# A change to a kernel

A Trainium2 kernel in raw Bass. Each change is traced through the code before it is run; then its result is given, and at the end why.

## The inputs

From the reference program:

~~~python
D_MODEL = 1024
BATCH = 1
SEQ = 256
DEPTH = 1
CHUNK = 64
Q_BLOCK = 128
HEAD_DIM = 64
D_MIX = D_MODEL
SB_HEADS = 8
SB_WIDTH = SB_HEADS * HEAD_DIM
RW_WIDTH = D_MIX - SB_WIDTH
RW_HEADS = RW_WIDTH // HEAD_DIM
DECAY_LORA = 64
AAA_LORA = 64
GATE_LORA = 128
RW_PROJ = 3 * RW_WIDTH + DECAY_LORA + AAA_LORA + GATE_LORA
PROJ_WIDTH = 3 * SB_WIDTH + RW_PROJ
D_FF = 2816
FFN_HALF = 0.5
RMS_EPS = 1e-6
LNX_EPS = 64e-5
GRID_W = 64
CTX_LEN = 256
A_HEADS = 8
A_KV_HEADS = 2
A_GROUPS = A_HEADS // A_KV_HEADS
B_HEADS = 8
B_KV_HEADS = 2
B_GROUPS = B_HEADS // B_KV_HEADS
WINDOW = 128
BLOCK = 128
ROPE_THETA = 10000.0
CONV_WIDTH = 3
LN_EPS = 1e-5
QK_EPS = 1e-6
N_MOD = 6
DEEPNORM_ALPHA = (2.0 * DEPTH) ** 0.25
DEEPNORM_BETA = (8.0 * DEPTH) ** -0.25
OFF_QA = 0
OFF_KA = OFF_QA + A_HEADS * HEAD_DIM
OFF_VA = OFF_KA + A_KV_HEADS * HEAD_DIM
OFF_QB = OFF_VA + A_KV_HEADS * HEAD_DIM
OFF_KB = OFF_QB + B_HEADS * HEAD_DIM
OFF_VB = OFF_KB + B_KV_HEADS * HEAD_DIM
def setup_inputs(seed=0):
    out = dict(first_inputs(seed))
    for name, value in second_inputs(seed + 1).items():
        if name != "x":
            out[name + "_2"] = value
    return out
def setup_inputs(seed=0):
    import zlib
    import numpy as np
    out = dict(_drawn_inputs(seed))
    spreads = {}
    factors = {'sb_q_norm': 4.313,
     'sb_k_norm': 4.529,
     'rw_w2': 6.397,
     'rw_a0': 4.218,
     'rw_k_k': 5.569,
     'rw_k_a': 3.489,
     'rw_ln_w': 4.018,
     'rw_ln_b': 8.0,
     'norm_ffn2': 3.541,
     'ctx_2': 8.0,
     'c_ctx_2': 5.106,
     'b_mod_2': 6.092,
     'b_in_2': 8.0,
     'attn_sink_2': 8.0,
     'q_norm_g_2': 8.0,
     'k_norm_g_2': 8.0,
     'w_branch_b_2': 3.617,
     'ln1_b_2': 2.872,
     'conv_b_2': 8.0,
     'ln2_b_2': 2.851}
    for name, (base, spread) in spreads.items():
        noise = np.random.default_rng([zlib.crc32(name.encode()), seed]).standard_normal(out[name].shape)
        drawn = base * np.exp(spread * noise) if base else spread * noise
        out[name] = jnp.asarray(drawn.astype(out[name].dtype))
    for name, factor in factors.items():
        out[name] = (out[name] * factor).astype(out[name].dtype)
    return out
~~~

## The kernel

This version passes the check below. Parts that the changes do not touch are left out, as marked.

~~~python
from contextlib import ExitStack
import concourse.bass as bass
from concourse import mybir
F32 = mybir.dt.float32
F32R = mybir.dt.float32r
BF16 = mybir.dt.bfloat16
ALU = mybir.AluOpType
ACT = mybir.ActivationFunctionType
ds = bass.ds
P = 128
SEQ = 256
TB = SEQ // P
D = 1024
KT = D // P
HALF = D // 2
D_FF = 2816
PAIRS = D_FF // (2 * P)
SLAB = 2048
RING = 3
N_FFN = 3 * PAIRS
N_WIN, N_MOD, N_OUT, N_CTX, N_WIN2, N_BRANCH = 13, 9, 4, 2, 14, 4
B_FFN1 = 0
B_WIN = B_FFN1 + N_FFN
B_MOD = B_WIN + N_WIN
B_OUT1 = B_MOD + N_MOD
B_CTX = B_OUT1 + N_OUT
B_FFN2 = B_CTX + N_CTX
B_WIN2 = B_FFN2 + N_FFN
B_BRANCH = B_WIN2 + N_WIN2
B_OUT2 = B_BRANCH + N_BRANCH
B_FFN3 = B_OUT2 + N_OUT
N_SLABS = B_FFN3 + N_FFN
N_SIDE = 6 * D // 256 - N_MOD
S_FFN1, S_WIN = B_FFN1, B_WIN
S_OUT1, S_CTX, S_FFN2, S_WIN2, S_BRANCH, S_OUT2, S_FFN3 = (
    b - N_MOD for b in (B_OUT1, B_CTX, B_FFN2, B_WIN2, B_BRANCH, B_OUT2, B_FFN3))
N_SPLIT = N_SLABS - N_MOD
RMS_EPS = 1e-6
LN_EPS = 1e-5
LNX_EPS = 64e-5
DECAY_SCALE = 0.6065306597126334
DEEPNORM_ALPHA = 2.0 ** 0.25
HEAD = 64
SCALE = HEAD ** -0.5
NEG = -1.0e30
LEAD = 1
ACTS, VECS, PARTS = 9, 12, 5
POOL_STEPS = 5
MOD_TILES = 2 * N_MOD
V = {}
# ... lines 51 to 57 stand in the diff
C_ALL = {"ident": (0, 128), "ones": (128, 128), "heads": (256, 64), "spread": (320, 512)}
N_ALL = 832
C_MIX = {"mask2": (0, 256), "lower": (256, 128), "same16": (384, 128), "only32": (512, 128), "only64": (640, 128),
         "suffix": (768, 128), "minus": (896, 128), "sbmask": (1024, 384), "sbneg": (1408, 384),
         "block": (1792, 128), "mean": (1920, 128), "chunk": (2048, 256)}
N_MIX = 2304
C_ATT = {"cos": (0, 256), "sin": (256, 256), "rot": (512, 128), "band": (640, 256)}
N_ATT = 896
N_ROW = 4 * D + 256 + 8
def build_block(nc, slabs, mods, x, ctx_t, vecs, c_all, c_mix, c_att, lora, rows, out):
    stack = ExitStack()
    with stack:
        def sb(name, shape, dt=F32, where=stack):
            return where.enter_context(nc.sbuf_tensor(name, shape, dt))
        def sem(name):
            return stack.enter_context(nc.semaphore(name))
        stage = sb("stage", [P, RING, SLAB])
        X = sb("x_res", [P, TB, D])
        HF = sb("h_full", [P, KT, SEQ])
        VEC = sb("vec", [P, N_VEC])
        CA = sb("c_all_sb", [P, N_ALL])
# ... lines 79 to 84 stand in the diff
        MODP = sb("mod_p", [P, 48, 2])
        ident = CA[:, 0:128]
        ones = CA[:, 128:256]
        def spread(j):
            return CA[0:16, 320 + j * 128:448 + j * 128]
        def heads(j):
            return CA[:, 256 + 16 * j:272 + 16 * j]
        w_mix = ExitStack()
        ANV = sb("anv", [P, TB, 8, 128], where=w_mix)
        BTOK = sb("b_tok", [P, TB, 512], where=w_mix)
        KTOK = sb("k_tok", [P, TB, 512], where=w_mix)
        VTOK = sb("v_tok", [P, TB, 512], where=w_mix)
        NR = sb("n_r", [P, 16, 256], where=w_mix)
        MB = sb("m_b", [P, 16, 256], where=w_mix)
        AU = sb("a_u", [P, TB, 8, 128], where=w_mix)
        RT = sb("r_t", [P, 4, SEQ], where=w_mix)
        w_mix.close()
        WHI = sb("w_hi", [P, RING, SLAB], F32R)
        WLO = sb("w_lo", [P, RING, SLAB], F32R)
        HHI = sb("h_hi", [P, KT, SEQ], F32R)
        HLO = sb("h_lo", [P, KT, SEQ], F32R)
        a_mix = ExitStack()
        U = sb("u", [P, 22, SEQ], where=a_mix)
        SBV = sb("sb_v", [P, TB, 512], where=a_mix)
        early = ExitStack()
        EA = sb("e_a", [P, 4, SEQ], where=early)
        ER = sb("e_r", [P, 4, SEQ], where=early)
        EI = sb("e_i", [P, 4, SEQ], where=early)
        AA = sb("aa", [P, 4, SEQ], where=early)
        KK = sb("kk", [P, 4, SEQ], where=early)
# ... lines 115 to 164 left out
        CX = sb("ctx_f", [P, KT, SEQ], where=ffn)
        CHI = sb("ctx_hi", [P, KT, SEQ], F32R, where=ffn)
        CLO = sb("ctx_lo", [P, KT, SEQ], F32R, where=ffn)
# ... lines 168 to 182 left out
        MF = sb("m_f", [P, KT, SEQ], where=att)
        MHI = sb("m_hi", [P, KT, SEQ], F32R, where=att)
        MLO = sb("m_lo", [P, KT, SEQ], F32R, where=att)
# ... lines 186 to 206 left out
        x_new = sem("x_new")
# ... lines 208 to 259 left out
        row_loaded = sem("row_loaded")
# ... lines 261 to 289 left out
        ln_normed = sem("ln_normed")
# ... lines 291 to 302 left out
        def vcol(name, j=0):
            return VEC[:, V[name] + j:V[name] + j + 1]
# ... lines 305 to 309 left out
        def _(sp):
            sp.dma_start(X[:, :, :], x.rearrange("t p n -> p t n")).then_inc(x_loaded, 16)
            sp.dma_start(VEC[:, :], vecs).then_inc(vec_loaded, 16)
# ... lines 313 to 326 left out
            sp.wait_ge(x_new, 20)
# ... lines 328 to 330 left out
        def _(pool):
# ... lines 332 to 335 left out
            def side(slot, i, acc):
                done = i * (RING * POOL_STEPS) + slot * POOL_STEPS
                pool.wait_ge(side_loaded[slot], i * 16 + 16)
                by = SC[:, :, 0:1].broadcast_to([P, KT, 256])
                w = MST[:, slot, :].rearrange("p (k n) -> p k n", k=KT)
                pool.tensor_tensor(w, w, by, ALU.mult).then_inc(side_step, 1)
                for n in range(1, POOL_STEPS - 1):
                    half = SLAB >> n
                    pool.wait_ge(side_step, done + n)
                    pool.tensor_tensor(MST[:, slot, 0:half], MST[:, slot, 0:half], MST[:, slot, half:2 * half], ALU.add)\
# ... lines 346 to 360 left out
            pool.wait_ge(x_new, 16)
            with pool.Fori(0, 6) as i:
                for par in range(2):
                    if par:
                        pool.wait_ge(hidden_done, LEAD + i * 2 + 2 * PAIRS)
                    else:
                        pool.wait_ge(hidden_done, LEAD + i * 2 + (2 * PAIRS - 1))
                    pool.tensor_copy(CW[:, par, :], VEC[:, ds(i * 32 + (V["conv"] + 16 * par), 16)]).then_inc(taps_ready, 1)
        @block.tensor
        def _(pe):
            def mm(out_ap, lhs, rhs, start):
                return pe.matmul(out_ap, lhs, rhs, start=start, stop=True, skip_group_check=True)
            def three(out_ap, w_hi, w_lo, h_high, h_low, first, swap=False):
                ins = None
                for n, (w, h) in enumerate(((w_hi, h_high), (w_hi, h_low), (w_lo, h_high))):
# ... lines 376 to 378 left out
            def columns(slot, c, out_ap, hi, lo):
                for k in range(KT):
# ... lines 381 to 384 left out
            def turn_x(src):
                for k in range(KT):
# ... lines 387 to 409 left out
            def ffn_products(q, turn, b):
# ... lines 411 to 414 left out
                with pe.Fori(0, PAIRS // 2) as i:
                    for par in range(1, 3):
                        p = i * 2 + par
                        pe.wait_ge(hidden_done, LEAD + i * 2 + (PAIRS * q + par - 1))
                        gate_up(b - 1, p, par % 2)
                        pe.wait_ge(hid_lo, i * 2 + (PAIRS * q + par))
                        pe.wait_ge(lo_ready, i * 6 + (b + 3 * par + 2))
                        down(slot_of(b + 1), 1 - par % 2)
                pe.wait_ge(hid_lo, PAIRS * q + PAIRS)
# ... lines 424 to 431 left out
            pe.wait_ge(hidden_done, LEAD + PAIRS)
# ... lines 433 to 496 left out
            def mod_slabs(first, n):
                for i in range(first, first + n):
                    slot = (B_MOD + i) % RING
                    pe.wait_ge(stage_ready[slot], 16 * ((B_MOD + i) // RING + 1))
                    for c in range(2):
                        for k in range(KT):
# ... lines 503 to 587 left out
            def unit_stage(n, lane, half):
                blk, g = half, lane
                b0, b1, b2 = 3 * lane, 3 * lane + 1, 3 * lane + 2
# ... lines 591 to 610 left out
                if n == 1:
# ... lines 612 to 615 left out
                    for i in range(4):
# ... lines 617 to 619 left out
                        to = PS[:, b2, o:o + 128] if i < 2 else PS[:, 6, 256 * lane + o:256 * lane + o + 128]
# ... lines 621 to 626 left out
                elif n == 3:
# ... lines 628 to 630 left out
                    ins = four(b2, lambda i: NR[:, 8 * half + 4 * lane + i, 0:128],
                               lambda i: VTOK[:, blk, hs[i] * 64:hs[i] * 64 + 64], 64)
                elif n == 4:
# ... lines 634 to 636 left out
                    ins = four(b2, lambda i: t[3][:, i, :], lambda i: t[4][:, i, :])
# ... lines 638 to 641 left out
                elif n == 6:
                    wait(act=5, vec=6)
                    ins = four(b2, lambda i: t[3][:, i, :], lambda i: t[5][:, i, :])
# ... lines 645 to 650 left out
                elif n in (8, 10):
                    wait(act=6 if n == 8 else 7, vec=8 if n == 8 else 10)
                    ins = four(b2, lambda i: t[1][:, i, :], lambda i: t[2][:, i, :])
# ... lines 654 to 656 left out
                else:
# ... lines 658 to 665 left out
                    for i in range(4):
                        h = hs[i]
                        pb, o = 64 * (h % 2), (h // 2 - 2 * g) * 64
                        ins = mm(PS[pb:pb + 64, b2, o:o + 64], AU[rs:rs + 64, blk, h, 0:64],
# ... lines 670 to 748 left out
            def values(s, bank, hi, lo):
                pe.wait_ge(lo_ready, s + 1)
                slot = slot_of(s)
                for t in range(TB):
                    for k in range(KT):
# ... lines 754 to 763 left out
            pe.wait_ge(x_new, 12)
# ... lines 765 to 833 left out
                    pe.wait_ge(o_scaled, i // 4 - 1)
                for par, copied in enumerate((pt_act, pt_vec)):
                    pe.wait_ge(copied, i + 1)
                    o = j * 128 + par * 64
                    for k in range(4):
                        ins = mm(PS[:, 6 + t, o:o + 64], PT[:, i % 2, par, k * P:(k + 1) * P],
                                 VALL[:, k, br * 128 + par * 64:br * 128 + par * 64 + 64], k == 0)
                ins.then_inc(pv_done, 1)
            for i in range(18):
                if i < 16:
                    score(i)
                if 1 <= i < 17:
                    turn_p(i - 1)
                if i >= 2:
                    weigh(i - 2)
            pe.wait_ge(o_scaled, 4)
            turn_x(OT)
            for half in range(2):
                for br in range(2):
                    s = S_BRANCH + 2 * half + br
                    pe.wait_ge(h_lo, 10)
                    pe.wait_ge(lo_ready, s + 1)
                    slot = slot_of(s)
                    for c in range(4):
                        o = (c % 2) * 256
                        for k in range(4):
                            a = k * 512 + c * P
                            ins = three(PS[:, 4 * half + 2 * br + c // 2, o:o + 256], WHI[:, slot, a:a + P],
                                        WLO[:, slot, a:a + P], HHI[:, 4 * br + k, :], HLO[:, 4 * br + k, :], k == 0)
# ... lines 863 to 869 stand in the diff
        def _(act):
            n_step = [0]
            def step(ins):
                n_step[0] += 1
                ins.then_inc(act_step, 1)
            def own():
                act.wait_ge(act_step, n_step[0])
            def high(base, p=0):
                slot = slot_of(base)
                act.wait_ge(stage_ready[slot], p * 16 + 16 * ((base + shift(base)) // RING + 1))
                if not (isinstance(p, int) and base + 3 * p < RING):
                    act.wait_ge(slabs_used, p * 3 + (base - RING + 1))
                act.activation(WHI[:, slot, :], stage[:, slot, :], ACT.Copy).then_inc(hi_ready, 1)
            def norm_sums(n, ready):
                for t in range(TB):
                    ready(t)
                    step(act.activation(XS[:, t, :], X[:, t, :], ACT.Square, accum_out=SM[:, t:t + 1]))
                own()
                act.activation(SM[:, 2:4], SM[:, 0:2], ACT.Sqrt, scale=1.0 / D, bias=EPS[:, 0:1]).then_inc(root, 1)
            def h_high(turn):
                for half in range(2):
                    act.wait_ge(h_full, 4 * turn + 2 * half + 2)
                    act.activation(HHI[:, 4 * half:4 * half + 4, :], HF[:, 4 * half:4 * half + 4, :], ACT.Copy)\
                       .then_inc(h_hi, 1)
            def ffn_act(q, b, tail):
                def pair(p, par, i, first=False, ahead=2):
                    k = i * 2 if i is not None else 0
                    six = 2 * i if i is not None else 0
                    if not first:
                        high(b + 3 * par + 2, six)
                    act.wait_ge(slabs_used, six * 3 + (b + 3 * par + (2 if first else 1)))
                    act.wait_ge(hidden_done, LEAD + k + max(PAIRS * q + par - 1, 0))
# ... lines 902 to 913 left out
                    if ahead:
                        high(b + 3 * par + 3, six)
# ... lines 916 to 918 left out
                    act.wait_ge(hidden_done, LEAD + k + (PAIRS * q + par + 1))
# ... lines 920 to 922 left out
                    if ahead:
                        high(b + 3 * par + 4, six)
                pair(0, 0, None, first=True)
                loops = PAIRS // 2 - (0 if tail else 1)
# ... lines 927 to 929 left out
                if not tail:
                    pair(None, PAIRS - 2, None)
                    pair(None, PAIRS - 1, None, ahead=0)
            act.wait_ge(vec_loaded, 32)
            act.activation(SC[:, :, :].rearrange("p k n -> p (k n)"), VEC[:, V["c"]:V["c"] + 16], ACT.Silu)\
# ... lines 935 to 938 left out
            for s in range(3):
                high(s)
            h_high(0)
            ffn_act(0, S_FFN1, True)
            norm_sums(1, lambda t: act.wait_ge(x_new, 2 * t + 2))
            act.wait_ge(mod_done, 1)
            act.activation(MODV[:, MOD_TILES:48, 0], PS[:, 7, 0:2 * N_SIDE], ACT.Copy).then_inc(mod_copied, 1)
            h_high(1)
            high(S_WIN + 2)
# ... lines 948 to 951 left out
            for s in range(11):
                copy_u(s)
                if s + 3 < 13:
                    high(S_WIN + s + 3)
# ... lines 956 to 1003 left out
            def softplus_tail(g):
# ... lines 1005 to 1009 left out
                own()
                step(act.activation(z, z, ACT.Exp, scale=-1.0))
                own()
# ... lines 1013 to 1017 left out
            def outputs(n):
# ... lines 1019 to 1022 left out
                own()
# ... lines 1024 to 1037 left out
            def copies(n, lane, half):
                b0, b1, b2 = 3 * lane, 3 * lane + 1, 3 * lane + 2
                t, blk, g = T[lane], half, lane
                todo = {3: [(t[3], b0), ("nv", b2)], 4: [(t[1], b1), (t[2], b2)], 5: [(t[3], b1)],
                        7: [(t[1], b0)], 9: [(t[1], b0)], 11: [("au", b0)], 12: [("et", b2)]}.get(n, [])
# ... lines 1043 to 1074 left out
            for s in range(3):
                high(S_OUT1 + s)
            act.wait_ge(cat_ready, 2)
            act.activation(HHI[:, :, :], HF[:, :, :], ACT.Copy).then_inc(cat_hi, 1)
            high(S_OUT1 + 3)
# ... lines 1080 to 1082 left out
            act.dma_start(ROW[:, :], rows[0:1, 0:2 * D].broadcast_to([P, 2 * D])).then_inc(row_loaded, 16)
# ... lines 1084 to 1087 left out
            high(S_CTX)
# ... lines 1089 to 1092 left out
            high(S_CTX + 1)
            norm_sums(2, lambda t: act.wait_ge(x_new, 4 + 2 * t + 2))
            high(S_FFN2)
            high(S_FFN2 + 1)
            h_high(2)
            high(S_FFN2 + 2)
            ffn_act(1, S_FFN2, True)
            high(S_WIN2 + 2)
            h_high(3)
            def out_of(turn, s, to, tile, func=ACT.Identity):
                act.wait_ge(slabs_used, S_WIN2 + s + 1)
                for a in range(2):
                    ins = act.activation(to[a], PS[:, turn % 2, a * 256:a * 256 + 256], func, bias=vcol("b2", tile + a))
# ... lines 1106 to 1115 left out
            high(S_WIN2 + 3)
            act.wait_ge(p_copied, 1)
            act.activation(TR[:, 0:2, :].rearrange("p a n -> p (a n)"), KALL[:, 1, :], ACT.Square).then_inc(k_square, 1)
            high(S_WIN2 + 4)
            win2_out(2)
            high(S_WIN2 + 5)
# ... lines 1122 to 1125 left out
            high(S_WIN2 + 6)
            win2_out(4)
            high(S_WIN2 + 7)
            win2_out(5)
            high(S_WIN2 + 8)
# ... lines 1131 to 1136 left out
            for s in range(6, 14):
                win2_out(s)
                high(S_WIN2 + s + 3)
# ... lines 1140 to 1149 left out
                if i >= 2:
                    act.wait_ge(pv_done, i - 1)
                act.activation(PT[:, i % 2, 0, :], PS[:, 4, :], ACT.Copy).then_inc(pt_act, 1)
            for i in range(17):
                if i < 16:
                    exps(i)
                if i >= 1:
                    copy_pt(i - 1)
                if i == 8:
                    act.wait_ge(sink_in, 1)
                    act.activation(SM[:, 96:112], SM[:, 96:112], ACT.Exp).then_inc(sink_exp, 1)
            h_high(4)
            for half in range(2):
                act.wait_ge(merged, half + 1)
                part = slice(4 * half, 4 * half + 4)
                act.activation(MHI[:, part, :], MF[:, part, :], ACT.Copy).then_inc(m_hi, 1)
                high(S_BRANCH + 3 + 2 * half)
                high(S_BRANCH + 4 + 2 * half)
            high(S_OUT2 + 3)
            high(S_FFN3)
            def ln_act(n):
                for t in range(TB):
                    act.wait_ge(ln_var, 2 * n + t + 1)
                    act.activation(SM[:, 16 + 4 * t + 2:16 + 4 * t + 3], SM[:, 16 + 4 * t + 1:16 + 4 * t + 2], ACT.Sqrt,
                                   bias=EPS[:, 1:2]).then_inc(ln_root, 1)
                for t in range(TB):
                    act.wait_ge(ln_scale, 2 * n + t + 1)
                    for h in range(2):
                        part = X[:, t, h * HALF:(h + 1) * HALF]
                        act.activation(part, part, ACT.Identity, scale=SM[:, 19 + 4 * t:20 + 4 * t],
                                       bias=SM[:, 24 + t:25 + t]).then_inc(ln_normed, 1)
            high(S_FFN3 + 1)
            ln_act(0)
            act.wait_ge(x_new, 16)
            act.dma_start(ROW[:, :], rows[0:1, 2 * D:4 * D].broadcast_to([P, 2 * D])).then_inc(row_loaded, 16)
            h_high(5)
            high(S_FFN3 + 2)
            ffn_act(2, S_FFN3, False)
            ln_act(1)
        @block.vector
        def _(vec):
            n_step = [0]
            def step(ins):
                n_step[0] += 1
                ins.then_inc(vec_step, 1)
            def own():
                vec.wait_ge(vec_step, n_step[0])
            def low(base, p=0):
                slot = slot_of(base)
                vec.wait_ge(hi_ready, p * 3 + (base + 1))
                vec.tensor_tensor(WLO[:, slot, :], stage[:, slot, :], WHI[:, slot, :].bitcast(F32), ALU.subtract)\
                   .then_inc(lo_ready, 1)
                vec.wait_ge(lo_ready, p * 3 + (base + 1))
                vec.sem_inc(stage_free[slot], 1)
            def norm_scale(n):
                vec.wait_ge(root, n + 1)
                step(vec.reciprocal(SM[:, 4:6], SM[:, 2:4]))
                own()
                for t in range(TB):
                    vec.tensor_scalar(XS[:, t, :], X[:, t, :], SM[:, 4 + t:5 + t], None, ALU.mult)\
                       .then_inc(xs_ready, 1)
            def h_scale(turn, mul, add=None):
                for n in range(4):
                    vec.wait_ge(x_turned, 4 * turn + n + 1)
                    for k in (2 * n, 2 * n + 1):
                        ins = vec.tensor_scalar(HF[:, k, :], PS[:, 4 + n, (k % 2) * 256:(k % 2) * 256 + 256], mul(k),
                                                add(k) if add else None, ALU.mult, ALU.add if add else ALU.bypass)
                    ins.then_inc(h_full, 1)
                for half in range(2):
                    vec.wait_ge(h_hi, 2 * turn + half + 1)
                    part = slice(4 * half, 4 * half + 4)
                    vec.tensor_tensor(HLO[:, part, :], HF[:, part, :], HHI[:, part, :].bitcast(F32), ALU.subtract)\
                       .then_inc(h_lo, 1)
            def add_half(n, s, half=0.5):
                for t in range(TB):
# ... lines 1225 to 1228 left out
                    for n in range(2):
                        part = X[:, t, n * HALF:(n + 1) * HALF]
                        vec.scalar_tensor_tensor(part, PS[:, 2 * t + n, :], half, part, ALU.mult, ALU.add)\
                           .then_inc(x_new, 1)
            def ffn_vec(q, b, tail):
                def pair(par, i, first=False, ahead=2):
# ... lines 1235 to 1237 left out
                    if q == 2:
                        vec.wait_ge(center, k + (par + 1))
                        bank = 4 + 2 * (par % 2)
                        for m in range(2):
                            if m:
                                vec.wait_ge(tap_before, k + (par + 1))
                            for a in range(4):
# ... lines 1245 to 1247 left out
                                ins = vec.scalar_tensor_tensor(c, src, CW[:, par % 2, 4 * a + 2 * m:4 * a + 2 * m + 1],
                                                               c, ALU.mult, ALU.add)
# ... lines 1250 to 1252 left out
                    vec.wait_ge(silu_done, k + (PAIRS * q + par + 1))
                    vec.wait_ge(hid_hi, LEAD + k + max(PAIRS * q + par - 1, 0))
# ... lines 1255 to 1259 left out
                    vec.wait_ge(hid_hi, LEAD + k + (PAIRS * q + par + 1))
# ... lines 1261 to 1265 left out
                with vec.Fori(0, PAIRS // 2 - (0 if tail else 1)) as i:
                    for par in range(1, 3):
                        pair(par, i)
                if not tail:
                    pair(PAIRS - 2, None)
                    pair(PAIRS - 1, None, ahead=0)
# ... lines 1272 to 1279 left out
            h_scale(0, lambda k: VEC[:, V["g1"] + k:V["g1"] + k + 1])
# ... lines 1281 to 1285 left out
            h_scale(1, lambda k: vcol("g2", k))
            low(S_WIN + 2)
            step(vec.tensor_scalar(KA1[:, :], VEC[:, V["ka"]:V["ka"] + 4], -1.0, 1.0, ALU.mult, ALU.add))
            def shift_tokens(s):
                vec.wait_ge(u_copied, s + 1)
                own()
# ... lines 1292 to 1294 left out
                own()
                for a in range(2):
                    ins = vec.scalar_tensor_tensor(U[:, 2 * s + a, :], DT[:, a, :], vcol("mu", 2 * s + a),
                                                   U[:, 2 * s + a, :], ALU.mult, ALU.add)
# ... lines 1299 to 1301 left out
            for s in range(7):
                shift_tokens(s)
                low(S_WIN + s + 3)
                if s == 3:
                    vec.wait_ge(sigma_ready, 2)
                    for j in range(4):
                        step(vec.tensor_tensor_scan(ER[:, j, :], mixc("chunk"), EA[:, j, :], 0.0, ALU.mult, ALU.add))
                    own()
                    vec.tensor_tensor(flat(EA), flat(ER), flat(EA), ALU.subtract).then_inc(decay_ready, 1)
                if s == 4:
                    vec.wait_ge(sigma_ready, 3)
                    vec.wait_ge(shifted, 5)
                    for m in range(2):
                        for a in range(2):
                            j = 2 * m + a
                            step(vec.tensor_scalar(DT[:, a, :], AA[:, j, :], vcol("ka", j), KA1[:, j:j + 1],
                                                   ALU.mult, ALU.add))
                        own()
                        step(vec.tensor_tensor(U[:, 2 + 2 * m:4 + 2 * m, :], U[:, 2 + 2 * m:4 + 2 * m, :], DT[:, :, :],
                                               ALU.mult))
                        own()
            vec.wait_ge(head_root, 1)
            step(vec.tensor_scalar(RN[:, 0, :], RN[:, 0, :], 1e-12, None, ALU.max))
            own()
# ... lines 1326 to 1344 left out
            own()
# ... lines 1346 to 1356 left out
            def softplus(g):
                part = slice(2 * (g % 2), 2 * (g % 2) + 2)
                vec.wait_ge(ln_ready, g + 1)
                step(vec.scalar_tensor_tensor(LT[:, part, :], PS[:, part, 0:384], 0.0, ZT[:, part, :], ALU.max, ALU.add))
                own()
# ... lines 1362 to 1380 left out
            def shares(n, lane, half):
                b0, b1, b2 = 3 * lane, 3 * lane + 1, 3 * lane + 2
# ... lines 1383 to 1393 left out
                if n == 1:
# ... lines 1395 to 1397 left out
                    vec.tensor_tensor(t[0][:, 0:2, :], tiles(b2)[:, 0:2, :], two, ALU.mult)
                    done(vec.tensor_tensor(t[0][:, 2:4, :], tiles(6)[:, 2 * lane:2 * lane + 2, :], two, ALU.mult))
                    done(vec.tensor_tensor(NR[:, at:at + 4, :], double(b0), over(mixc("mask2"), 4), ALU.mult))
                elif n == 2:
# ... lines 1402 to 1406 left out
                    part(t[5], t[1][:, :, :], ident, ALU.add)
                elif n == 3:
                    done(vec.tensor_copy(t[4][:, :, :], tiles(b1)))
                elif n in (4, 5, 6, 8, 10):
                    to, old, bank = {4: (6, 5, b0), 5: (5, 6, b0), 6: (6, 5, b2), 8: (5, 6, b2), 10: (6, 5, b2)}[n]
                    done(vec.tensor_tensor(t[to][:, :, :], t[old][:, :, :], tiles(bank), ALU.add))
# ... lines 1413 to 1418 left out
                elif n == 12:
                    r = AR[:, 4 * g + blk:4 * g + blk + 3:2, 1, :]
                    done(vec.tensor_tensor(RT[:, 2 * g:2 * g + 2, blk * P:(blk + 1) * P],
                                           PS[:, b1, 0:256].rearrange("p (a n) -> p a n", a=2), r, ALU.add))
# ... lines 1423 to 1426 left out
            for c in range(3):
# ... lines 1428 to 1430 left out
                if c:
                    through = PS[:, 0, 0:256].rearrange("p (a n) -> p a n", a=4)
                    step(vec.tensor_tensor(ST[:, c, :, :], through, ST[:, c - 1, :, :], ALU.add))
                    own()
                    step(vec.tensor_tensor(ST[:, c, :, :], src, ST[:, c, :, :], ALU.add))
                    own()
# ... lines 1437 to 1446 left out
            own()
            for j in range(4):
                step(vec.scalar_tensor_tensor(YC[:, j, :], YS[:, j, :], vcol("lnw", j), RKR[:, j, :], ALU.mult, ALU.add))
            own()
            for j in range(4):
                ins = vec.scalar_tensor_tensor(HF[:, 4 + j, :], YC[:, j, :], vcol("lnb", j), U[:, 6 + j, :],
                                               ALU.add, ALU.mult)
# ... lines 1454 to 1461 left out
            step(vec.tensor_tensor(MODV[:, 0:MOD_TILES, :], PS[:, 7, 0:2 * MOD_TILES].rearrange("p (a n) -> p a n", n=2),
                                   over(VEC[:, V["bmod"]:V["bmod"] + MOD_TILES], 2, 2), ALU.add))
            step(vec.tensor_tensor(MODV[:, MOD_TILES:48, 0], MODV[:, MOD_TILES:48, 0],
                                   VEC[:, V["bmod"] + MOD_TILES:V["bmod"] + 48], ALU.add))
            own()
            vec.tensor_scalar(MODP[:, 0:MOD_TILES, :], MODV[:, 0:MOD_TILES, :], 1.0, None, ALU.add).then_inc(mod_ready, 1)
            vec.tensor_scalar(MODP[:, MOD_TILES:48, 0], MODV[:, MOD_TILES:48, 0], 1.0, None, ALU.add)\
# ... lines 1469 to 1471 left out
            for half in range(2):
                for k in range(4 * half, 4 * half + 4):
                    ins = vec.tensor_scalar(CX[:, k, :], CX[:, k, :], MODP[:, 8 + k, 1:2], MODV[:, k, 1:2],
                                            ALU.mult, ALU.add)
                ins.then_inc(ctx_full, 1)
            for r in range(4):
                if r >= 2:
                    vec.wait_ge(gate_rows, r - 1)
                for a in range(4):
                    col = (16 if r < 2 else 40) + 4 * (r % 2) + a
                    ins = vec.tensor_scalar(DG[:, r % 2, a, :], ident, MODV[:, col, 0:1], None, ALU.mult)
# ... lines 1483 to 1495 left out
            for n in range(2):
                vec.tensor_scalar(KALL[:, n, 256:512], PS[:, 4, n * 256:n * 256 + 256], vcol("b2", n), None, ALU.add)\
                   .then_inc(ctx_copied, 1)
            def add_value_bias(to, bank):
                return vec.tensor_tensor(to, PS[:, bank, :].rearrange("p (a n) -> p a n", a=2),
                                         over(ROWS[:, 0:256], 2), ALU.add)
# ... lines 1502 to 1504 left out
            h_scale(2, lambda k: vcol("g3", k))
# ... lines 1506 to 1509 left out
            h_scale(3, lambda k: MODP[:, 8 + k, 0:1], lambda k: MODV[:, k, 0:1])
# ... lines 1511 to 1518 left out
            vec.scalar_tensor_tensor(KALL[:, 1, :], KALL[:, 1, :], vcol("kg"), PS[:, 4, :], ALU.mult, ALU.mult)\
               .then_inc(rope_in, 1)
            low(S_WIN2 + 6)
            def rope(n, to, src, bank, tiles):
                cos, sin = over(CT[:, 0:256], tiles), over(CT[:, 256:512], tiles)
                ps = PS[:, bank:bank + (tiles + 1) // 2, :].rearrange("p b (a n) -> p (b a) n", a=2)[:, 0:tiles, :]
                vec.wait_ge(rotated, n)
                step(vec.tensor_tensor(TR[:, 0:tiles, :], ps, sin, ALU.mult))
                step(vec.tensor_tensor(to, src, cos, ALU.mult))
                own()
                return vec.tensor_tensor(to, to, TR[:, 0:tiles, :], ALU.add)
            rope(1, QN[:, 0:4, :], QR[:, 2:6, :], 5, 4).then_inc(roped, 1)
            low(S_WIN2 + 7)
            vec.wait_ge(rotated, 2)
            for n in range(2):
                src, to = (QR[:, 0, :], KALL[:, 0, 0:256]) if n == 0 else (KALL[:, 1, 0:256], KALL[:, 1, 0:256])
                step(vec.tensor_tensor(TK[:, n, :], PS[:, 3, n * 256:n * 256 + 256], CT[:, 256:512], ALU.mult))
                step(vec.tensor_tensor(to, src, CT[:, 0:256], ALU.mult))
                own()
                vec.tensor_tensor(to, to, TK[:, n, :], ALU.add).then_inc(roped, 1)
            low(S_WIN2 + 8)
            vec.wait_ge(head_root, 6)
            vec.reciprocal(RA[:, 0:256], RA[:, 0:256]).then_inc(head_rn, 1)
            low(S_WIN2 + 9)
            vec.wait_ge(head_spread, 8)
            q = flat(QR[:, 6:10, :])
            vec.scalar_tensor_tensor(q, q, vcol("qg"), PS[:, 5:7, :].rearrange("p a n -> p (a n)"), ALU.mult, ALU.mult)\
               .then_inc(rope_in, 1)
            low(S_WIN2 + 10)
            vec.wait_ge(rope_in, 2)
# ... lines 1549 to 1554 stand in the diff
                br, t, j = i // 8, (i // 4) % 2, i % 4
                vec.wait_ge(scored, i + 1)
                ps = PS[:, 2 * (i % 2):2 * (i % 2) + 2, :]
                if br == 0:
                    o = 128 * (1 - t)
                    step(vec.tensor_tensor(ps[:, :, o:o + 128], ps[:, :, o:o + 128],
                                           over(CT[:, 640 + 128 * t:768 + 128 * t], 2), ALU.add))
                    own()
                at = 2 * i
                step(vec.tensor_reduce(SM[:, at % 16:at % 16 + 2], ps, mybir.AxisListType.X, ALU.max))
                own()
                to, mx = SM[:, 32 + at:34 + at], SM[:, at % 16:at % 16 + 2]
                if br == 0:
                    vec.scalar_tensor_tensor(to, mx, -SCALE, NS[:, j:j + 5:4], ALU.mult, ALU.min).then_inc(max_done, 1)
                else:
                    vec.tensor_scalar(to, mx, -SCALE, None, ALU.mult).then_inc(max_done, 1)
            def scale_o(n):
                br, t = n // 2, n % 2
                vec.wait_ge(pv_done, 4 * n + 4)
                at = 64 + 8 * n
                if br == 0:
                    step(vec.tensor_tensor(SM[:, at:at + 8], SM[:, at:at + 8], SM[:, 96 + 8 * n:104 + 8 * n], ALU.add))
                    own()
                step(vec.reciprocal(SM[:, at:at + 8], SM[:, at:at + 8]))
                own()
                vec.tensor_tensor(OT[:, t, br * 512:br * 512 + 512].rearrange("p (h c) -> p h c", h=8),
                                  PS[:, 6 + t, :].rearrange("p (h c) -> p h c", h=8),
                                  SM[:, at:at + 8].unsqueeze(2).broadcast_to([P, 8, 64]), ALU.mult).then_inc(o_scaled, 1)
            for i in range(17):
                if i < 16:
# ... lines 1585 to 1590 left out
                if i == 7:
                    vec.wait_ge(max_done, 8)
                    for t in range(TB):
                        for par in range(2):
                            ins = vec.tensor_tensor(SM[:, 96 + 8 * t + par:104 + 8 * t + par:2],
                                                    SM[:, 32 + 8 * t + par:40 + 8 * t + par:2],
                                                    ROWS[:, 256 + 4 * par:260 + 4 * par], ALU.add)
                    ins.then_inc(sink_in, 1)
                if i == 9:
                    vec.wait_ge(sink_exp, 1)
                if i in (9, 13, 15):
                    scale_o((9, 13, 15).index(i))
            scale_o(3)
            h_scale(4, lambda k: 1.0)
            for half in range(2):
                vec.wait_ge(slabs_used, S_BRANCH + 2 * half + 2)
                part = slice(4 * half, 4 * half + 4)
                bank = 4 * half
                step(vec.tensor_tensor(flat(MF[:, part, :]), flat(GT[:, part, :]),
                                       PS[:, bank:bank + 2, :].rearrange("p a n -> p (a n)"), ALU.mult))
                step(vec.tensor_tensor(flat(MT), flat(GT[:, 8 + 4 * half:12 + 4 * half, :]),
                                       PS[:, bank + 2:bank + 4, :].rearrange("p a n -> p (a n)"), ALU.mult))
                own()
                vec.tensor_tensor(flat(MF[:, part, :]), flat(MF[:, part, :]), flat(MT), ALU.add).then_inc(merged, 1)
                vec.wait_ge(m_hi, half + 1)
                vec.tensor_tensor(MLO[:, part, :], MF[:, part, :], MHI[:, part, :].bitcast(F32), ALU.subtract)\
                   .then_inc(m_lo, 1)
                low(S_BRANCH + 3 + 2 * half)
                low(S_BRANCH + 4 + 2 * half)
            low(S_OUT2 + 3)
            low(S_FFN3)
            def layer_norm(n, used):
                vec.wait_ge(block_done, 4 + n)
                vec.wait_ge(row_loaded, 16 * n + 16)
                vec.wait_ge(gate_row_copied, 4)
                def residual(t):
                    y = PS[:, 2 * t:2 * t + 2, :].rearrange("p a n -> p (a n)")
                    step(vec.tensor_tensor(YT[:, t, :], GB[:, n, :], y, ALU.mult))
                    own()
                    step(vec.scalar_tensor_tensor(X[:, t, :], X[:, t, :], DEEPNORM_ALPHA, YT[:, t, :], ALU.mult, ALU.add))
                    own()
                    for h in range(2):
                        step(vec.bn_stats(BN[:, t, h, :], X[:, t, h * HALF:(h + 1) * HALF]))
                    own()
                    vec.bn_aggr(SM[:, 16 + 4 * t:18 + 4 * t], BN[:, t, :, :].rearrange("p a n -> p (a n)"))\
                       .then_inc(ln_var, 1)
                def factors(t):
                    vec.wait_ge(ln_root, 2 * n + t + 1)
                    step(vec.reciprocal(SM[:, 19 + 4 * t:20 + 4 * t], SM[:, 18 + 4 * t:19 + 4 * t]))
                    own()
                    vec.scalar_tensor_tensor(SM[:, 24 + t:25 + t], SM[:, 16 + 4 * t:17 + 4 * t], -1.0,
                                             SM[:, 19 + 4 * t:20 + 4 * t], ALU.mult, ALU.mult).then_inc(ln_scale, 1)
                residual(0)
                vec.wait_ge(slabs_used, used)
# ... lines 1645 to 1650 stand in the diff
                        vec.wait_ge(ln_normed, 4 * n + 2 * t + h + 1)
                        step(vec.tensor_tensor(X[:, t, part], X[:, t, part], ROW[:, h * HALF:(h + 1) * HALF], ALU.mult))
                        own()
                        vec.tensor_tensor(X[:, t, part], X[:, t, part], ROW[:, D + h * HALF:D + (h + 1) * HALF], ALU.add)\
# ... lines 1655 to 1664 stand in the diff
    return np.ascontiguousarray(np.concatenate([np.asarray(p, np.float32).reshape(P, -1) for p in pieces], axis=1))
def constants():
    import numpy as np
    i, j = np.arange(P)[:, None], np.arange(P)[None, :]
    heads = np.zeros((P, 4, 16))
    spread = np.zeros((P, 4, P))
    for t in range(4):
        for h in range(2):
            heads[64 * h:64 * h + 64, t, 2 * t + h] = 1
            spread[2 * t + h, t, 64 * h:64 * h + 64] = 1
    c_all = place([np.eye(P), np.ones((P, P)), heads, spread], N_ALL)
    same = lambda n: i // n == j // n
    on = np.ones((P, P))
    strict = i < j
    c_mix = place([
        strict & same(64), (i <= j) & same(64),
        (j < i) & same(64),
        same(16), same(32) & ~same(16), same(64) & ~same(32),
        -1.0 * (i >= j), -on,
        strict, on, strict,
        np.where(strict, 0, NEG), 0 * on, np.where(strict, 0, NEG),
        same(64), same(64) / 64.0,
        np.where(np.arange(SEQ)[None, :] % 64 == 0, 0.0, 1.0) * np.ones((P, 1)),
    ], N_MIX)
    grid, theta, n_freq = 64, np.float32(10000.0), HEAD // 4
    freq = theta ** (-np.arange(n_freq, dtype=np.float32) / np.float32(n_freq))
    pos = np.arange(SEQ)
    where = np.arange(P) % HEAD
    axis = np.where((where < 32)[:, None], (pos // grid)[None, :], (pos % grid)[None, :]).astype(np.float32)
    angle = axis * freq[where % 16][:, None].astype(np.float32)
# ... lines 1695 to 1704 left out
def layout(i):
# ... lines 1706 to 1713 left out
    def ffn(gate, up, down):
        g, u, d = by_columns(gate), by_columns(up), by_rows(down)
        order = [g[0], u[0]]
        for p in range(1, PAIRS):
            order += [g[p], u[p], d[p - 1]]
        return order + [d[PAIRS - 1]]
    w = f["w_in"][0]
    sb, rw = w[:, :1536], w[:, 1536:]
    win = np.concatenate([rw[:, 1536:1664], rw[:, 1664:1792], rw[:, 512:1024], rw[:, 0:512], rw[:, 1024:1536],
                          sb[:, 0:1024]], axis=1)
    w2 = f["w_in_2"][0]
    by_head = np.concatenate([np.arange(h * HEAD, (h + 1) * HEAD) for h in HEAD_ORDER])
    qa, ka, va = w2[:, 0:512][:, by_head], w2[:, 512:640], w2[:, 640:768]
    qb, kb, vb = w2[:, 768:1280][:, by_head], w2[:, 1280:1408], w2[:, 1408:1536]
    keys, values = np.concatenate([ka, kb], axis=1), np.concatenate([va, vb], axis=1)
    ba, bb = by_columns(f["w_branch_a_2"][0][by_head], 512), by_columns(f["w_branch_b_2"][0][by_head], 512)
    mod = by_columns(f["w_mod_2"][0])
    slabs = (ffn(f["ffn1_gate"][0], f["ffn1_up"][0], f["ffn1_down"][0])
             + list(by_columns(win)) + list(by_rows(sb[:, 1024:1536]))
             + list(mod[:N_MOD]) + list(by_rows(f["w_out"][0]))
             + list(by_columns(keys)) + list(by_columns(values))
             + ffn(f["ffn2_gate"][0], f["ffn2_up"][0], f["ffn2_down"][0])
             + list(by_columns(keys)) + list(by_columns(values))
             + list(by_columns(np.concatenate([qa, qb, w2[:, 1536:]], axis=1)))
             + [ba[0], bb[0], ba[1], bb[1]] + list(by_rows(f["w_out_2"][0]))
             + ffn(f["w_up_2"][0][:, :D_FF], f["w_up_2"][0][:, D_FF:], f["w_down_2"][0]))
    slabs = np.stack(slabs)
    def cols(v):
        return v.reshape(-1, P).T
    mu = f["rw_mu"][0]
    mu = np.concatenate([mu[1536:1664], mu[1664:1792], mu[512:1024], mu[0:512], mu[1024:1536]])
    b2 = f["b_in_2"][0]
    b2 = np.concatenate([b2[512:640], b2[1280:1408], b2[0:512][by_head], b2[768:1280][by_head], b2[1536:]])
    twice = lambda v: np.concatenate([v, v]).reshape(P, 1)
    cw, cb = f["conv_w_2"][0], f["conv_b_2"][0]
    taps = np.concatenate([cw, cb[None]], axis=0).reshape(4, 2, PAIRS, 2, P)
    taps = taps.transpose(4, 2, 1, 3, 0).reshape(P, PAIRS * 16)
    taps = np.concatenate([taps, np.zeros((P, 16), np.float32)], axis=1)
    c2 = np.stack([cols(f["c_2"][0]), cols(f["c_ctx_2"])], axis=2).reshape(P, 16)
    vecs = np.concatenate([
        cols(f["norm_ffn1"][0]), cols(f["norm_mix"][0]), cols(f["norm_ffn2"][0]), twice(f["sb_q_norm"][0]),
# ... lines 1755 to 1761 stand in the diff
    rows = np.concatenate([f["ln1_g_2"][0], f["ln1_b_2"][0], f["ln2_g_2"][0], f["ln2_b_2"][0],
                           b_in[640:768], b_in[1408:1536], f["attn_sink_2"][0]]).reshape(1, N_ROW)
    return {
        "slabs": slabs, "mods": np.ascontiguousarray(mod[N_MOD:]), "x": f["x"][0].reshape(TB, P, D),
        "ctx_t": f["ctx_2"][0].T.reshape(KT, P, SEQ).transpose(1, 0, 2),
        "vecs": vecs, "c_all": c_all, "c_mix": c_mix, "c_att": c_att, "lora": lora, "rows": rows,
    }
def kernel(**inputs):
    import numpy as np
    import concourse.bacc as bacc
    from concourse.bass_utils import run_bass_kernel_spmd
    nc = bacc.Bacc("TRN2", target_bir_lowering=False, num_devices=1)
    arrays = {f"in_{k}": np.ascontiguousarray(v) for k, v in layout(inputs).items()}
    args = [nc.dram_tensor(k, a.shape, mybir.dt.from_np(a.dtype), kind="ExternalInput").ap()
            for k, a in arrays.items()]
    out = nc.dram_tensor("out", (TB, P, D), F32, kind="ExternalOutput").ap()
    build_block(nc, *args, out)
    r = run_bass_kernel_spmd(nc, [arrays], core_ids=[0])
    return r.results[0]["out"].reshape(1, SEQ, D)
~~~

## The check

Each version is built for the chip and then run in the instruction-level simulator with its race detector on. The run must end, and the outputs must be finite and agree with the reference within bounds. A version can fail by a data race, a semaphore race, a deadlock, NaN or inf, wrong values, a read of memory that it has not written, or a refusal by the build. The simulator fills memory that was never written with NaN and refuses most reads of bytes that still belong to an earlier tile. The race detector takes semaphore waits and drains, with what follows from them, as order. Queue order serves between TensorE's matmuls and transposes, except in the row-tile case below; on another engine it does not order a compute instruction's write after an earlier compute instruction's read, whatever the distance. It also counts as data races, when nothing orders them, two engines on one PSUM bank and 32-partition quadrant, reads included; two matmuls from different row tiles of one tiling mode into one bank and quadrant; and two Pool instructions in which different Q7 cores both read or both write the same 16 partitions, the cores being counted from each operand's start partition. A wait on an engine's compute instruction covers its earlier compute instructions. Most reads of SBUF or PSUM bytes last written under another tensor's name are refused, padding included.

## Change 1, to the kernel above

~~~diff
--- before.py
+++ after.py
@@ -51,7 +51,7 @@
 _at = 0
 for _name, _n in (("g1", KT), ("g2", KT), ("g3", KT), ("sbq", 1), ("sbk", 1), ("sbo", 4), ("mu", 14),
                   ("w0", 4), ("a0", 4), ("kk", 4), ("ka", 4), ("rk", 4), ("lnw", 4), ("lnb", 4),
-                  ("c", 2 * KT), ("bmod", 48), ("b2", 26), ("qg", 1), ("kg", 1), ("conv", 16 * (PAIRS + 1))):
+                  ("c", 2 * KT), ("bmod", 48), ("b2", 26), ("qg", 1), ("kg", 1), ("ln1g", KT), ("ln1b", KT), ("conv", 16 * (PAIRS + 1))):
     V[_name] = _at
     _at += _n
 N_VEC = _at
@@ -79,6 +79,7 @@
         ZERO = sb("zero", [P, 512], BF16)
         MODV = sb("mod_v", [P, 48, 2])
         SC = sb("silu_c", [P, KT, 2])
+        GAIN = sb("gain", [P, 2, KT])
         BN = sb("bn", [P, TB, 2, 6])
         SM = sb("small", [P, 128])
         EPS = sb("eps", [P, 4])
@@ -863,7 +864,7 @@
                     ins.then_inc(slabs_used, 1)
             pe.wait_ge(m_lo, 2)
             out_products(S_OUT2, MHI, MLO)
-            pe.wait_ge(x_new, 16)
+            pe.wait_ge(ln_normed, 4)
             turn_x(X)
             ffn_products(2, 5, S_FFN3)
         @block.scalar
@@ -1549,6 +1550,11 @@
             rope(3, QN[:, 4:8, :], QR[:, 6:10, :], 3, 4).then_inc(roped, 1)
             for s in range(11, 17):
                 low(S_WIN2 + s)
+            step(vec.tensor_tensor(GAIN[:, 0, :], VEC[:, V["ln1g"]:V["ln1g"] + KT], MODP[:, 32:40, 0], ALU.mult))
+            step(vec.tensor_tensor(GAIN[:, 1, :], VEC[:, V["ln1b"]:V["ln1b"] + KT], MODP[:, 32:40, 0], ALU.mult))
+            own()
+            step(vec.tensor_tensor(GAIN[:, 1, :], GAIN[:, 1, :], MODV[:, 24:32, 0], ALU.add))
+            own()
             step(vec.tensor_scalar(NS[:, :], ROWS[:, 256:264], -1.0, None, ALU.mult))
             own()
             def maxima(i):
@@ -1645,6 +1651,7 @@
                 residual(1)
                 factors(0)
                 factors(1)
+            def layer_gain(n):
                 for t in range(TB):
                     for h in range(2):
                         part = slice(h * HALF, (h + 1) * HALF)
@@ -1655,10 +1662,12 @@
                            .then_inc(x_new, 1)
             low(S_FFN3 + 1)
             layer_norm(0, S_OUT2 + N_OUT)
-            h_scale(5, lambda k: MODP[:, 32 + k, 0:1], lambda k: MODV[:, 24 + k, 0:1])
+            h_scale(5, lambda k: GAIN[:, 0, k:k + 1], lambda k: GAIN[:, 1, k:k + 1])
+            layer_gain(0)
             low(S_FFN3 + 2)
             ffn_vec(2, S_FFN3, False)
             layer_norm(1, S_FFN3 + N_FFN)
+            layer_gain(1)
     return nc
 def place(pieces, width):
     import numpy as np
@@ -1755,7 +1764,7 @@
         twice(f["sb_k_norm"][0]), cols(f["sb_out_norm"][0]), cols(mu), cols(f["rw_w0"][0]), cols(f["rw_a0"][0]),
         cols(f["rw_k_k"][0]), cols(f["rw_k_a"][0]), cols(f["rw_r_k"][0].reshape(-1)), cols(f["rw_ln_w"][0]),
         cols(f["rw_ln_b"][0]), c2, cols(f["b_mod_2"][0]), cols(b2), twice(f["q_norm_g_2"][0]),
-        twice(f["k_norm_g_2"][0]), taps], axis=1)
+        twice(f["k_norm_g_2"][0]), cols(f["ln1_g_2"][0]), cols(f["ln1_b_2"][0]), taps], axis=1)
     c_all, c_mix, c_att = constants()
     lora = np.stack([np.concatenate([f["rw_w2"][0], f["rw_a2"][0]]), f["rw_g2"][0]], axis=1)
     b_in = f["b_in_2"][0]
~~~

### Trace

1. Diff by hunk.
- Column table: `("ln1g", KT), ("ln1b", KT)` go before `conv`; N_VEC grows by 16.
- New `GAIN` [P, 2, 8] F32 in SBUF, allocated in the outer stack.
- PE: the wait before the last `turn_x(X)` changes from `x_new` 16 to `ln_normed` 4.
- Vector: three products/sums fill GAIN from VEC, MODP[:, 32:40, 0] and MODV[:, 24:32, 0], ahead of the NS step.
- `layer_norm` is cut in two: its tail (X times ROW, plus ROW, `x_new` increments) becomes `layer_gain(n)`.
- Vector order becomes layer_norm(0), h_scale(5) with GAIN, layer_gain(0), low, ffn_vec, layer_norm(1), layer_gain(1).
- Host: two `cols(...)` pieces are put before `taps`.
- Not touched: scalar queue, Pool queue, SP queue.

2. Do the VEC columns agree with the host? The names run `qg`, `kg`, `ln1g`, `ln1b`, `conv`; the host list runs `q_norm_g_2`, `k_norm_g_2`, `ln1_g_2`, `ln1_b_2`, taps. `cols` gives [128, 8] for 1024 values, so 8 + 8 columns, matching KT twice. The Pool reads taps through `V["conv"]`, which moves with the table. The bytes come in with the `vecs` DMA. Space grows by 64 bytes for VEC and 64 for GAIN per partition; the total cannot be formed.

3. Are GAIN's sources written and ordered before it? MODV[:, 18:48, 0] gets its bias by a `step`, then `own()`. MODP[:, 18:48, 0] is written by the vector engine just after. The Trainium skill warns that a Vector read after a Vector write needs a semaphore; between that write and GAIN stand later steps with `own()`, for instance inside `rope`, and a wait on an engine's compute instruction covers its earlier compute ones. Columns 32:40 lie in 18:48, and 24:32 too. In the new code the two products are steps, `own()` follows, the add of MODV reads GAIN[:, 1, :] in place after it, and a second `own()` follows. Shapes are all [P, 8], SBUF, F32, with MODP/MODV stepping by 2. Legal and ordered.

4. Is the arithmetic sound? With z the normalised row, the block wants (z·g + b)(1 + s) + m. GAIN[0] = g(1+s), GAIN[1] = b(1+s) + m, and `h_scale` computes PS·GAIN[0] + GAIN[1]. In the turned layout, channel k·128 + p sits at column k of partition p, as `cols` places it. Values would agree.

5. PE's new wait: does `ln_normed` 4 cover all writes of X? `ln_act(0)` increments `ln_normed` once for each of two t and two h, so 4 comes with the last write. Each scalar write follows `ln_scale`, which the vector engine sends after its residual writes. So X is complete and normalised at `turn_x(X)`.

6. Does `layer_gain(0)` overwrite X while PE still reads it? Before it, `h_scale(5)` waits `x_turned` for 4 * 5 + n + 1, n = 0 to 3, so 21 to 24. The fourth covers the whole turn, and the write of X would come after. The increments inside `turn_x` are in lines left out, but the 4-per-turn count is what `h_scale` is written for. That hazard is ordered.

7. Which waits went with the moved `x_new` increments? First the count. `add_half` gives 4 per call (two t, two n). PE waits 12 before the fourth turn, and SP waits 20 at the end, so three calls give 12, `layer_gain(0)` makes 16 and `layer_gain(1)` makes 20. Level 16 thus exists only after all of layer_gain(0)'s four adds. The printed waiters on 16 are Pool (`pool.wait_ge(x_new, 16)`) and the scalar queue (`act.wait_ge(x_new, 16)`); PE no longer is.

8. Scalar queue, printed order: `high(S_FFN3 + 1)`, `ln_act(0)`, `act.wait_ge(x_new, 16)`, the ROW DMA, `h_high(5)`, `high(S_FFN3 + 2)`, `ffn_act(2, ...)`. So `h_high(5)` stands behind the wait for 16. `h_high(5)` waits `h_full` 22 and 24 and makes `h_hi` 11 and 12.

9. Vector queue, printed order: `layer_norm(0, ...)`, `h_scale(5, ...)`, `layer_gain(0)`. Run by hand: residuals, factors, then h_scale(5). x_turned 21..24 arrive, as PE needs only `ln_normed` 4. HF is written and `h_full` reaches 24. Next, with half = 0, `vec.wait_ge(h_hi, 2 * turn + half + 1)` is a wait for h_hi ≥ 11.

10. Who gives h_hi 11? `h_high` has the only printed increments of `h_hi`, two per call: turns 0 to 4 give 10, and the eleventh is the first of h_high(5). That instruction is behind the scalar queue's wait for `x_new` 16. At that moment x_new is 12, and its next increments are in layer_gain(0), behind the vector engine's wait for h_hi 11. Could the scalar wait be met another way? No: both queues execute their waits in program order, and SP, Pool and PE print no increment of `x_new`.

11. In the version before, layer_norm(0) sent all four `x_new` increments before h_scale(5), so the scalar wait passed. The reordering of vector work closes a circle: act waits on vec, vec waits on act. PE then stalls in ffn_products for `h_lo`, Pool at 16; neither can break it.

12. Is something met earlier? ROW is still guarded from reload by the wait of 16. Banks 4 to 7 for the turn were last read by the vector engine in the merge, which PE has seen through `m_lo` 2; banks 0 to 3 are the residual's. The left-out body of `turn_x` is not guessed at. Nothing earlier shows a race or unwritten bytes.

13. Weighing: the cycle `x_new` 16 → `h_hi` 11 → `x_new` 16 is certain on every schedule. The forecast is that the run gets as far as the first layer norm and stops there, with the vector and scalar queues waiting on each other.

Verdict before the run: it deadlocks (chance of passing: 2 in 100).

### Result

The version deadlocked.

~~~text
DeadlockException: Deadlock detected!
simulate(): machine quiescent with 16 timeline(s) still parked — deadlock:
  core 0 I-258: parked on SemWait { wait: SyncWait { sync_type: semaphore, id: 120, ant_name: Some("x_new"), wait_mode: sem_ge_imm, wait_value: Some(16), wait_reg: None }, receive_overhead_ns: 8 }
  core 0 I-4394: parked on SemWait { wait: SyncWait { sync_type: semaphore, id: 127, ant_name: Some("h_lo_ready"), wait_mode: sem_ge_imm, wait_value: Some(12), wait_reg: None }, receive_overhead_ns: 12 }
  core 0 I-5530: parked on SemWait { wait: SyncWait { sync_type: semaphore, id: 120, ant_name: Some("x_new"), wait_mode: sem_ge_imm, wait_value: Some(16), wait_reg: None }, receive_overhead_ns: 4 }
  core 0 I-6723: parked on SemWait { wait: SyncWait { sync_type: semaphore, id: 126, ant_name: Some("h_hi_ready"), wait_mode: sem_ge_imm, wait_value: Some(11), wait_reg: None }, receive_overhead_ns: 7 }
[cut]
~~~

## Trying a fix

Step 10 found it. I-6723 is the vector queue at `h_hi` 11; the two `x_new` 16 waits are the scalar queue's and Pool's; `h_lo` 12 is PE's. The repair puts `h_high(5)` ahead of the scalar wait, keeping the ROW reload behind `layer_gain(0)`.

~~~diff
--- before.py
+++ after.py
@@ -1182,7 +1182,7 @@
             high(S_FFN3 + 1)
             ln_act(0)
+            h_high(5)
             act.wait_ge(x_new, 16)
             act.dma_start(ROW[:, :], rows[0:1, 2 * D:4 * D].broadcast_to([P, 2 * D])).then_inc(row_loaded, 16)
-            h_high(5)
             high(S_FFN3 + 2)
             ffn_act(2, S_FFN3, False)
~~~

`h_high(5)` needs only `h_full` 22 and 24, so `h_hi` reaches 12, `h_scale(5)` ends and `layer_gain(0)` raises `x_new` to 16. ROW stays guarded. The scalar wait still precedes `high(S_FFN3 + 2)`, whose `hi_ready` the vector engine awaits, ordering its X writes before `layer_norm(1)`. No count or space changes. The risk lies in left-out waits, likely small, such as those in `turn_x` and the last FFN. Chance of passing: 88 in 100.

The patched version passed the check.

The run confirms that moving `h_high(5)` alone ahead of the scalar wait is enough: it ended in a pass, and no second fault showed. It settles nothing about a chip. The patch cures the fault, adds no wait and keeps the moved `layer_gain(0)`. The message names no queues. That `h_lo` 12 is "PE's" rests on left-out lines and should read likely; the other owners follow from the printed waits.

## Why change 1 failed

The rule comes from the code: a wait cannot be met by increments queued behind a wait that depends on it. In the original kernel `layer_norm(0)` raised `x_new` to 16 before `h_scale(5, ...)`, which protected these lines. A chip would hang too, by the Trainium skill's page "Debugging Trainium Hangs", which names unsatisfiable semaphore waits as a cause; not run.

The trace in hindsight. Step 10 decided it, and it holds. The recount agrees: 3 × 4 = 12, then 16 and 20; `h_hi` wanted 2 × 5 + 0 + 1 = 11.

Step 6 rested on the left-out body of `turn_x`, and the pass of the patched version shows no race there. Step 11's `h_lo` stall of PE rested on left-out lines of `ffn_products`; the message's `h_lo_ready` wait for 12 fits it. What SP waits on is not in the printed part of the message, which is cut after four of its 16 parked waits. No second fault was named, and the run of the patched version showed none.

To carry over. When a block that increments a semaphore is moved later on one queue, list every other queue's waits on that count, and check whether work queued behind such a wait feeds a wait that now comes before the moved block.
